# A change to a kernel

A Trainium2 kernel in raw Bass. Each change is traced through the code before it is run; then its result is given, and at the end why.

## The inputs

From the reference program:

~~~python
D_MODEL = 1024
BATCH = 1
SEQ = 1024
DEPTH = 2
DEC_BATCH = 8
DEC_SEQ = 1
PAST_LEN = 8192
PAGE_SIZE = 128
N_EVEN = (DEPTH + 1) // 2
N_ODD = DEPTH // 2
HG_H = 4
HG_DK = 128
HG_DV = D_MODEL // 2 // HG_H
NSA_H = 8
NSA_DH = D_MODEL // 2 // NSA_H
NSA_KV = 2
NSA_R = NSA_H // NSA_KV
NSA_BLK = 64
NSA_TOPK = 16
NSA_WINDOW = 512
NSA_CMP_HID = NSA_DH
NSA_QB = 128
NSA_Q = NSA_H * NSA_DH
GLA_H = 4
GLA_DK = D_MODEL // 2 // GLA_H
GLA_DV = D_MODEL // GLA_H
GLA_RANK = 16
GLA_TAU = 16.0
CHUNK = 32
D_FF = ((-(-8 * D_MODEL // 3) + 255) // 256) * 256
EPS = 1e-6
NEG = -1e30
TINY = 1e-30
HG_W = 2 * HG_H * HG_DK + 2 * HG_H * HG_DV
NSA_W = NSA_Q + 6 * NSA_KV * NSA_DH + 3 * NSA_H
EVEN_W = HG_W + NSA_W
EVEN_OUT = HG_H * HG_DV + NSA_H * NSA_DH
ODD_W = 2 * GLA_H * GLA_DK + 2 * GLA_H * GLA_DV + GLA_RANK
ODD_OUT = GLA_H * GLA_DV
kernel_name = 'hybrid_hgrn2_nsa_gla_decoder_step'
~~~

The reference program's inputs, by name, type and shape:

~~~text
x_prompt: float32 [1, 1024, 1024]
x_sample: float32 [8, 1, 1024]
cache_nsa_kv: float32 [1, 640, 128, 4, 2, 64]
cache_win_kv: float32 [1, 8, 512, 2, 2, 64]
state_hgrn: float32 [1, 8, 4, 128, 128]
state_gla: float32 [1, 8, 4, 128, 256]
page_table: int32 [8, 64]
w_in_even: float32 [1, 1024, 3352]
hg_lb_logits: float32 [2, 512]
hg_norm: float32 [1, 128]
nsa_cmp_pos: float32 [1, 2, 64, 64]
nsa_cmp_w1: float32 [1, 2, 4096, 64]
nsa_cmp_w2: float32 [1, 2, 64, 64]
w_out_even: float32 [1, 1024, 1024]
w_in_odd: float32 [1, 1024, 3088]
gla_wa2: float32 [1, 16, 512]
gla_ba: float32 [1, 512]
gla_norm: float32 [1, 256]
w_out_odd: float32 [1, 1024, 1024]
norm_mix: float32 [2, 1024]
norm_ffn: float32 [2, 1024]
norm_final: float32 [1024]
ffn_w13: float32 [2, 1024, 5632]
ffn_w2: float32 [2, 2816, 1024]
~~~

## The kernel

This version passes the check below. Parts that the changes do not touch are left out, as marked.

~~~python
from contextlib import ExitStack, contextmanager
import numpy as np
import concourse.bass as bass
from concourse import mybir
F32 = mybir.dt.float32
F32R = mybir.dt.float32r
I32 = mybir.dt.int32
ALU = mybir.AluOpType
ACT = mybir.ActivationFunctionType
AX_X = mybir.AxisListType.X
ds = bass.ds
P = 128
DM = 1024
KT = DM // P
SEQ = 1024
NB = 8
TOK = SEQ + NB
CH = TOK // 3
CHUNKS = [(c, slice(c * CH, (c + 1) * CH)) for c in range(3)]
QT = SEQ // P
PAST = 8192
PAGE = 128
NPG = PAST // PAGE
G, R, DH = 2, 4, 64
ROWS = NB * G * R
BLK = 64
PBLK = SEQ // BLK
SBLK = PAST // BLK
TOPK = 16
WIN = 512
# ... lines 31 to 35 left out
HEADS = 4
# ... lines 37 to 43 left out
        self.sem, self.n, self.reg, self.start, self.per = sem, 0, None, 0, 0
# ... lines 45 to 59 left out
ONE = 1
@contextmanager
def started(nc, sems, more={}):
    for sem in sems:
        nc.gpsimd.sem_inc(sem, ONE + more.get(sem, 0))
    nc.all_engine_barrier()
    with nc.Block() as block:
        yield block
@contextmanager
def phase(nc, label):
    sems = []
    def sem(name):
        sems.append(nc.alloc_semaphore(f"{label}_{name}"))
        return sems[-1]
    with ExitStack() as ctx:
        yield ctx, sem, sems
    nc.clear_and_free_semaphores(sems)
    nc.all_engine_barrier()
def carve(t, off, shape, p0=0, p1=P):
    n = int(np.prod(shape))
    v = t[p0:p1, off:off + n]
    if len(shape) == 1:
        return v
    names = "abcde"[:len(shape)]
    return v.rearrange(f"p ({' '.join(names)}) -> p {' '.join(names)}", **dict(zip(names, shape)))
def alloc(nc, ctx, m):
    m.at_xt = nc.sbuf_base + -nc.sbuf_base % 32
    def sb(name, shape, dt=F32):
        return ctx.enter_context(nc.sbuf_tensor(name, shape, dt))
    m.XT = sb("XT", [P, KT, TOK])
    m.XL = nc.alloc_sbuf_tensor_at("XL", [P, KT, TOK], F32R, offset=m.at_xt)
# ... lines 91 to 103 left out
    m.PS = ctx.enter_context(nc.psum_tensor("PS", [P, 8, 512], F32))
    m.w_in = [ctx.enter_context(nc.semaphore(f"w_in{i}")) for i in range(2)]
    m.wh_ready = [ctx.enter_context(nc.semaphore(f"wh_ready{i}")) for i in range(2)]
    m.wl_ready = [ctx.enter_context(nc.semaphore(f"wl_ready{i}")) for i in range(2)]
    m.w_first = ctx.enter_context(nc.semaphore("w_first"))
    m.x_moved = ctx.enter_context(nc.semaphore("x_moved"))
    m.moves = 0
# ... lines 111 to 116 stand in the diff
    m.t = 2
# ... lines 118 to 121 left out
def mixer_memory(nc, m, label):
# ... lines 123 to 128 stand in the diff
        m.WR = sb("WR", [P, WRN])
        m.RAW = carve(m.WR, 0, (2, HK))
        m.WH = nc.alloc_sbuf_tensor_at(f"{label}_WH", [P, 2, HK], F32R, offset=at_w + 4 * 2 * HK)
        m.WL = nc.alloc_sbuf_tensor_at(f"{label}_WL", [P, 2, HK], F32R, offset=at_w + 4 * 4 * HK)
        m.at_ar = nc.sbuf_base + -nc.sbuf_base % 32
        m.AR = sb("AR", [P, ARN])
# ... lines 135 to 137 left out
def output_memory(nc, m, label):
    m.at_ot = nc.sbuf_base + -nc.sbuf_base % 32
    with nc.sbuf_tensor(f"{label}_OT", [P, KT * TOK], F32) as m.OT:
        m.O = carve(m.OT, 0, (KT, TOK))
        yield
def load_tile(sp, m, off, src, i=0, per=0):
    t = m.t + off
    for half in range(2):
        sp.wait_ge(m.wl_ready[half], i * per + t)
        sp.dma_start(m.RAW[:, half], src[:, half * HK:(half + 1) * HK]).then_inc(m.w_in[half], 16)
def split_tile(pool, m, off, i=0, per=0):
    t = m.t + off
    for half in range(2):
# ... lines 151 to 158 left out
    for half in range(2):
# ... lines 160 to 172 left out
def evac_wait(eng, m, off, i=0, per=0):
    for c in range(3):
        eng.wait_ge(m.acc_free[c], i * per + m.t + off + 1)
def acc_wait(eng, m, off, c, i=0, per=0):
# ... lines 177 to 183 left out
    def select(view, op, base, pattern, mult, fill=0.0):
# ... lines 185 to 203 left out
        half = m.cum[:, 1 + lv].rearrange("p (b c h) -> p b c h", b=n, c=2)
# ... lines 205 to 213 left out
def norm_roots(nc, m, SQ, RSTD, d=None):
    with (nc.semaphore("sq_ready") as sq_ready, nc.semaphore("sq_added") as sq_added,
          nc.semaphore("ss_ready") as ss_ready, nc.semaphore("std_ready") as std_ready, ExitStack() as ctx):
        x_in = [ctx.enter_context(nc.semaphore(f"x_in{n}")) for n in range(KT // 2)] if d else []
        block = ctx.enter_context(nc.Block())
# ... lines 219 to 221 left out
            def _(sp):
                load_stream(nc, m, d, sp, x_in)
                sp.wait_ge(x_in[KT // 2 - 1], 32)
            @block.gpsimd
            def _(pool):
                fill_constants(m, pool)
        @block.scalar
        def _(act):
            for k in range(KT):
                if d and k % 2 == 0:
                    act.wait_ge(x_in[k // 2], 16 if k // 2 < KT // 2 - 1 else 32)
                if k >= 2:
                    act.wait_ge(sq_added, k - 1)
                act.activation(SQ[:, k % 2], m.XT[:, k], ACT.Square).then_inc(sq_ready, 1)
            for c, cols in CHUNKS:
                act.wait_ge(ss_ready, c + 1)
                act.activation(RSTD[:, cols], m.PS[:, 5 + c, 0:CH], ACT.Sqrt, bias=EPS, scale=1.0 / DM)\
                   .then_inc(std_ready, 1)
        @block.vector
        def _(dve):
            for k in range(KT):
                dve.wait_ge(sq_ready, k + 1)
                if k == 0:
                    dve.tensor_copy(RSTD, SQ[:, 0]).then_inc(sq_added, 1)
                else:
                    dve.wait_ge(sq_added, k)
                    dve.tensor_tensor(RSTD, RSTD, SQ[:, k % 2], ALU.add).then_inc(sq_added, 1)
            for c, cols in CHUNKS:
                dve.wait_ge(std_ready, c + 1)
                m.dve.chain(dve, dve.reciprocal(RSTD[:, cols], RSTD[:, cols]))
# ... lines 252 to 289 left out
        half, k = x // (KT // 2), x % (KT // 2)
# ... lines 291 to 305 left out
def back_half(nc, m, label, gi, w_out, w13, w2, keep=None, out=None):
    RING = 4
    T1, T2 = 2 * FT, NP2 * KT
    HEAD = ONE + RING
    GROUPS = CHUNKS
    with ExitStack() as mem, phase(nc, label) as (ctx, sem, sems):
        def sb(name, shape, dt):
            return mem.enter_context(nc.sbuf_tensor(f"{label}_{name}", shape, dt))
# ... lines 314 to 329 left out
        o_done, o_added = sem("o_done"), sem("o_added")
        sq_ready, sq_added = sem("sq_ready"), sem("sq_added")
        ss_ready, std_ready, rstd_ready = sem("ss_ready"), sem("std_ready"), sem("rstd_ready")
        x_ready, xh_ready, xl_ready = sem("x_ready"), sem("xh_ready"), sem("xl_ready")
        w_used = sem("w_used")
        silu_ready, h_ready = sem("silu_ready"), sem("h_ready")
# ... lines 336 to 338 left out
        block = ctx.enter_context(started(nc, sems, {q: RING for q in (wl_ready, w_used, silu_ready, h_ready, hl_ready, added)}))
# ... lines 340 to 491 left out
            def hidden(g, i, v):
                act.wait_ge(h_ready, i * 2 + g * FT + v + 1 + HEAD)
                act.activation(HH[:, ds(i * 2 + v, 1)], TMP[:, v:v + 1], ACT.Copy).then_inc(hh_ready, 1)
# ... lines 495 to 540 left out
        def _(dve):
# ... lines 542 to 584 left out
            def scale(g, k):
# ... lines 586 to 644 left out
def project_attention(nc, m, d):
    NT = m.NT
    with (nc.semaphore("n_ready") as n_ready, nc.semaphore("xh_ready") as xh_ready,
          nc.semaphore("xl_ready") as xl_ready, nc.Block() as block):
        @block.sync
        def _(sp):
            with sp.Fori(0, NNSA // 2) as i:
                for u in range(2):
                    load_tile(sp, m, u, d["w_even"][ds(i * 2 + u, 1)].rearrange("n p c -> p (n c)"), i, 2)
            load_tile(sp, m, TGATE, d["w_even"][TGATE])
            for g in range(G):
                half = slice(g * DH, (g + 1) * DH)
                for kv in range(2):
                    sp.dma_start(m.W1D[kv][half], d["w1_dlh"][:, kv]).then_inc(m.w_cmp_in, 16)
                sp.dma_start(m.W2D[half], d["w2_hd"]).then_inc(m.w_cmp_in, 16)
                sp.dma_start(m.PET[half], d["pe_dl"]).then_inc(m.w_cmp_in, 16)
            sp.dma_start(m.NSL, d["nslope"]).then_inc(m.w_cmp_in, 16)
        @block.tensor
        def _(pe):
            mm_chase(pe, m, xl_ready)
            with pe.Fori(0, NNSA // 2) as i:
                for u in range(2):
                    mm_tile(pe, m, 1 + u, i, 2)
        @block.gpsimd
        def _(pool):
            with pool.Fori(0, NNSA // 2) as i:
                for u in range(2):
                    split_tile(pool, m, u, i, 2)
            split_tile(pool, m, TGATE)
        @block.vector
        def _(dve):
            lower_tokens(dve, m, 0, n_ready, xh_ready, xl_ready)
            m.dve.up(dve.memset(m.VCB, 0.0))
            m.dve.chain(dve, dve.memset(m.KCZ, 0.0))
# ... lines 679 to 684 stand in the diff
                        acc_wait(act, m, u, c, i, 2)
                        act.activation(NT[:, ds(i * 2 + u, 1), cols], m.PS[:, c:c + 1, 0:CH], ACT.Copy,
                                       scale=DH ** -0.5).then_inc(m.acc_free[c], 1)
            with act.Fori(0, 3) as i:
# ... lines 689 to 697 left out
def lower_bounds(nc, m, d):
# ... lines 699 to 701 left out
    with nc.semaphore("logits_in") as logits_in, nc.semaphore("exp_ready") as exp_ready, nc.Block() as block:
        @block.sync
        def _(sp):
            sp.dma_start(LG, d["lb"]).then_inc(logits_in, 16)
        @block.vector
        def _(dve):
            dve.wait_ge(logits_in, 16)
            t.chain(dve, dve.tensor_tensor(MX, LG[:, 0], LG[:, 1], ALU.max))
            t.chain(dve, dve.tensor_tensor(LG, LG, MX.unsqueeze(1).to_broadcast([P, 2, HEADS]), ALU.subtract))
            dve.wait_ge(exp_ready, 1)
            t.chain(dve, dve.tensor_tensor(MX, LG[:, 0], LG[:, 1], ALU.add))
            t.chain(dve, dve.reciprocal(MX, MX))
            t.chain(dve, dve.tensor_tensor(m.LB[:, 0], LG[:, 0], MX, ALU.mult))
            t.up(dve.tensor_scalar(m.LB[:, 1], m.LB[:, 0], -1.0, 1.0, ALU.mult, ALU.add))
        after = t.n - 4
        @block.scalar
        def _(act):
            act.wait_ge(t.sem, after)
            act.activation(LG, LG, ACT.Exp).then_inc(exp_ready, 1)
def gate_factor(nc, m, d):
    with (nc.semaphore("n_ready") as n_ready, nc.semaphore("xh_ready") as xh_ready,
          nc.semaphore("xl_ready") as xl_ready, nc.Block() as block):
        @block.sync
        def _(sp):
            load_tile(sp, m, 0, d["w_odd"][0])
        @block.gpsimd
        def _(pool):
            split_tile(pool, m, 0)
            m.pool.up(pool.memset(m.O[0:32, KT - 1, :], 1.0))
        @block.tensor
        def _(pe):
            mm_chase(pe, m, xl_ready)
        @block.vector
        def _(dve):
            lower_tokens(dve, m, 2, n_ready, xh_ready, xl_ready)
        ones_set = m.pool.n
        @block.scalar
        def _(act):
            upper_tokens(act, m, n_ready, xh_ready)
            act.wait_ge(m.pool.sem, ones_set)
            for c, cols in CHUNKS:
                acc_wait(act, m, 0, c)
                act.activation(m.O[0:RANK, KT - 1, cols], m.PS[0:RANK, c, 0:CH], ACT.Copy).then_inc(m.acc_free[c], 1)
    m.t += 1
def linear_attention(nc, m, d, gla, x_back):
    V = GV if gla else P
    VT = V // P
# ... lines 749 to 755 left out
    at = [0]
# ... lines 757 to 766 left out
    LNH = nc.alloc_sbuf_tensor_at("gla_LNH" if gla else "hgrn_LNH", [P, QT, P], F32R,
                                  offset=m.at_ot + 4 * TOK * (HEADS - 1) * VT)
# ... lines 769 to 773 left out
    AS = take(2, P)
# ... lines 775 to 803 left out
    HEAD = ONE + 1
# ... lines 805 to 847 left out
        block = ctx.enter_context(started(nc, sems + [acc_read]))
# ... lines 849 to 1339 left out
def attention_memory(nc, m):
    W = m.WR
# ... lines 1342 to 1381 left out
def prepare_attention(nc, m, d):
    NT = m.NT
    halves = [slice(g * DH, (g + 1) * DH) for g in range(G)]
    with (nc.semaphore("z_ready") as z_ready, nc.semaphore("kv_out") as kv_out,
          nc.semaphore("kh_ready") as kh_ready, nc.semaphore("kl_ready") as kl_ready,
          nc.semaphore("q0_ready") as q0_ready,
          nc.semaphore("h_sum") as h_sum, nc.semaphore("h_ready") as h_ready,
          nc.semaphore("c_sum") as c_sum, nc.semaphore("c_read") as c_read,
          nc.semaphore("rows_out") as rows_out, nc.semaphore("v_turned") as v_turned, nc.semaphore("g_turned") as g_turned, nc.Block() as block):
# ... lines 1391 to 1396 stand in the diff
        @block.gpsimd
        def _(pool):
# ... lines 1399 to 1411 left out
            select(m.WINDOW, WIN, [[-1, WIN + P]], 1, NEG)
# ... lines 1413 to 1418 stand in the diff
            for kv in range(2):
                for g in range(G):
                    half = slice(g * DH, (g + 1) * DH)
                    dve.tensor_tensor(m.KCZ[half, kv, g].rearrange("p (b l) -> p b l", l=BLK),
# ... lines 1423 to 1437 left out
            dve.wait_ge(c_sum, 2)
            dve.tensor_copy(m.KCT, m.PS[:, 2, 0:PBLK]).then_inc(c_read, 1)
# ... lines 1440 to 1491 left out
def attention(nc, m, d):
    assert PBLK <= TOPK
    NT, SS, PT, VN = m.NT, m.SS, m.PT, m.VN
    STEPS = [(g, kind, i) for g in range(G) for kind in range(2) for i in range(QT)]
    NS = len(STEPS)
# ... lines 1497 to 1499 left out
    before = np.cumsum([0] + ngroup).tolist()
# ... lines 1501 to 1504 left out
    with phase(nc, "attention") as (ctx, sem, sems):
# ... lines 1506 to 1508 left out
        bias_ready = sem("bias_ready")
# ... lines 1510 to 1523 left out
        coef_ready = sem("coef_ready")
# ... lines 1525 to 1535 stand in the diff
                    pool.tensor_tensor(m.KHD[1][g][half], NT[halves[g], TKW, 0:SEQ],
                                       m.ones[halves[g], 0:1].to_broadcast([DH, SEQ]), ALU.mult).then_inc(kx_ready, 1)
            pool.wait_ge(kx_ready, 4 + ONE)
            for half in halves:
                pool.tensor_tensor(m.KL[1][0][half], NT[halves[0], TKW, 0:SEQ], m.KHD[1][0][halves[0]].bitcast(F32),
                                   ALU.subtract).then_inc(kx_ready, 1)
            pool.wait_ge(kx_ready, 6 + ONE)
# ... lines 1543 to 1551 stand in the diff
                    if s < 2:
                        pe.wait_ge(ot_read, r * 2 + ONE)
                    pe.wait_ge(s_ready, r * NS + max(s - 1, 0) + ONE)
# ... lines 1555 to 1563 left out
                def turn_probs(s):
                    pe.wait_ge(p_ready, r * NS + s + 1 + ONE)
                    for b in range(ngroup[s]):
# ... lines 1567 to 1570 left out
                                              SS[:, s % 2, j * P:(j + 1) * P], m.ident[:])
# ... lines 1572 to 1577 stand in the diff
                        mm = pe.matmul(m.PS[:, 6 + s % 2, 0:P], PT[:, s % 2, j], VN[:, kind, first_key[s] + j],
# ... lines 1579 to 1582 left out
                pe.wait_ge(o_added, r * NS + ONE)
                for i in range(QT):
                    for g in range(G):
                        c0 = (i * G + g) * 2 * PBLK
# ... lines 1587 to 1592 stand in the diff
                    for i in range(b * 4, b * 4 + 4):
# ... lines 1594 to 1601 stand in the diff
                pe.wait_ge(co_read, r * 2 + 2 + ONE)
                for s in range(NS):
                    if s + 1 < NS:
                        scores(s + 1)
# ... lines 1606 to 1611 stand in the diff
                    for i in range(b * 4, b * 4 + 4):
                        mm = pe.transpose(m.PS[:, b, i % 4 * P:(i % 4 + 1) * P], m.OH[:, i], m.ident[:])
# ... lines 1614 to 1622 stand in the diff
                                   ACT.Copy).then_inc(cpt_read, 1)
                def expo(s):
                    n = ntile[s] * P
                    act.wait_ge(s_ready, r * NS + s + 1 + ONE)
# ... lines 1627 to 1629 left out
                for s in range(NS):
                    if s + 1 < NS:
                        expo(s + 1)
                    for b in range(ngroup[s]):
                        n = before[s] + b
                        act.wait_ge(pt_ready, r * NGR + n + 1 + ONE)
                        act.wait_ge(pv_ready, r * NS + max(s - 1, 0) + ONE)
                        j0, j1 = b * 4, min(b * 4 + 4, ntile[s])
# ... lines 1638 to 1643 stand in the diff
                       .then_inc(q_ready, 1)
                for b in range(2):
                    act.wait_ge(ot_ready, r * 2 + b + 1 + ONE)
                    act.activation(m.O[:, ds(r + HEADS, 1), b * 512:b * 512 + 512], m.PS[:, b:b + 1, :], ACT.Copy)\
                       .then_inc(ot_read, 1)
        @block.vector
        def _(dve):
# ... lines 1651 to 1656 left out
            for g in range(G):
# ... lines 1658 to 1669 stand in the diff
                def score(s):
                    g, kind, i = STEPS[s]
                    n = ntile[s] * P
                    bias = m.AS[:, g, SEQ - n:SEQ] if kind == 0 else m.AW[:, g, WIN + P - n:WIN + P]
# ... lines 1674 to 1676 left out
                for g in range(G):
                    slope = m.NSL[:, ds(r, 1), g:g + 1].rearrange("p a b -> p (a b)")
                    dve.scalar_tensor_tensor(out=m.SC[:, :, g], in0=m.CDIST, scalar=slope, in1=m.CNEG,
                                             op0=ALU.mult, op1=ALU.add).then_inc(bias_ready, 1)
                for g in range(G):
                    slope = m.NSL[:, ds(r, 1), g:g + 1].rearrange("p a b -> p (a b)")
                    dve.wait_ge(s_ready, r * NS + ONE)
                    dve.scalar_tensor_tensor(out=m.AS[:, g], in0=m.DIST, scalar=slope, in1=m.CAUSAL,
                                             op0=ALU.mult, op1=ALU.add).then_inc(bias_ready, 1)
                    dve.scalar_tensor_tensor(out=m.AW[:, g], in0=m.DIST[:, SEQ - WIN - P:SEQ], scalar=slope,
                                             in1=m.WINDOW, op0=ALU.mult, op1=ALU.add).then_inc(bias_ready, 1)
                dve.wait_ge(coef_ready, r * NS * 2 + ONE)
                dve.tensor_copy(m.GR, m.GN.rearrange("p a b r g -> p (a b) r g")[:, :, ds(r, 1), :]
                                .rearrange("p a r g -> p a (r g)").rearrange("p (a b) g -> p a b g", b=3))\
                   .then_inc(bias_ready, 1)
                dve.wait_ge(bias_ready, (r + 1) * 7 + ONE)
                dve.wait_ge(cs_ready, r + 1 + ONE)
                both = m.PS[:, 7, :].rearrange("p (a b h c) -> p a b h c", a=QT, b=G, h=2)
                dve.tensor_tensor(m.SC, m.SC, both[:, :, :, 0], ALU.add).then_inc(cp_step, 1)
                dve.wait_ge(cp_step, r * 10 + 1 + ONE)
                dve.tensor_tensor(m.SC, m.SC, both[:, :, :, 1], ALU.add).then_inc(cp_step, 1)
# ... lines 1698 to 1704 left out
                dve.tensor_reduce(m.RC, m.SC, AX_X, ALU.add).then_inc(cp_step, 1)
# ... lines 1706 to 1708 left out
                dve.reciprocal(m.RC, m.RC).then_inc(cp_step, 1)
                dve.wait_ge(cp_step, r * 10 + 8 + ONE)
# ... lines 1711 to 1716 stand in the diff
                    if b == 1:
                        score_waits(0)
                    dve.tensor_copy(m.OH[:, b * 4:b * 4 + 4], m.PS[:, 6 + b, :].rearrange("p (a b) -> p a b", b=P))\
                       .then_inc(co_read, 1)
                def add(s):
                    g, kind, i = STEPS[s]
                    part = m.OH[:, i, g * DH:(g + 1) * DH]
                    dve.wait_ge(coef_ready, (r * NS + s + 1) * 2 + ONE)
                    dve.wait_ge(pv_ready, r * NS + s + 1 + ONE)
                    if kind == 0:
                        dve.wait_ge(co_read, r * 2 + 2 + ONE)
                    else:
                        dve.wait_ge(o_added, r * NS + s - QT + 1 + ONE)
                    dve.scalar_tensor_tensor(out=part, in0=m.PS[:, 6 + s % 2, g * DH:(g + 1) * DH],
                                             scalar=m.SM[:, s:s + 1], in1=part, op0=ALU.mult, op1=ALU.add)\
# ... lines 1732 to 1738 stand in the diff
                score_waits(1)
                dve.tensor_copy(m.GR2, m.GR[:, :, 1:3]).then_inc(gr_ready, 1)
                score(1)
# ... lines 1742 to 1747 stand in the diff
                    dve.wait_ge(coef_ready, (r * NS + s) * 2 + 1 + ONE)
                    dve.tensor_tensor(m.SM[:, s:s + 1], m.SM[:, s:s + 1], m.GR2[:, i, kind, g:g + 1], ALU.mult)\
# ... lines 1750 to 1759 left out
NBG16 = NB * G
def sample_memory(m):
    W = m.WR
    at = [0]
    def o(*shape, parts=P, t=m.OT):
        v = carve(t, at[0], shape, 0, parts)
        at[0] += int(np.prod(shape))
        return v
    m.SN = o(NNSA, NB)
    m.QM = o(17 * ROWS)
    m.QD = o(G, R, NB)
    m.SD = o(G, 4, NB)
    m.QR = o(ROWS, parts=DH)
    m.GX = o(NB, G * R, parts=24)
# ... lines 1774 to 1780 stand in the diff
    assert at[0] <= 4 * TOK, at[0]
    m.KW = carve(m.AR, 0, (NBG16, WIN // 2))
    m.VW = carve(m.AR, 4096, (NBG16, WIN // P, DH))
    m.SW = carve(m.AR, 8192, (WIN + 1,), 0, ROWS)
# ... lines 1785 to 1798 stand in the diff
    m.RK = carve(W, 144, (NBG16,))
    m.EQ = carve(W, 160, (2, SBLK))
    m.OHS = carve(W, 416, (NB, G, TOPK))
    m.WBJ = carve(W, 672, (2, NB, G, TOPK))
# ... lines 1803 to 1806 left out
    m.BR = carve(W, 1712, (TOPK,), 0, ROWS)
    m.BI = carve(W, 1728, (2, 8, BLK), 0, ROWS)
    m.SL = carve(W, 2752, (TOPK * BLK + 1,), 0, ROWS)
    m.PLT = carve(W, 3780, (8, ROWS))
# ... lines 1811 to 1816 stand in the diff
        table_in, win_in = sem("table_in"), sem("win_in")
        sn_ready = sem("sn_ready")
        pe_step, act_step = sem("pe_step"), sem("act_w")
        gx_ready = sem("gx_ready")
        qm_ready = sem("qm_ready")
# ... lines 1822 to 1827 stand in the diff
            sp.dma_start(C, d["table"]).then_inc(table_in, 16)
            sp.dma_start(m.WD, d["win_dist"]).then_inc(table_in, 16)
# ... lines 1830 to 1835 stand in the diff
        levels_set = m.pool.n
# ... lines 1837 to 1842 stand in the diff
            act.wait_ge(m.pool.sem, levels_set)
            act.activation(m.CR[:], m.LC[:, 0:(LEVELS + 2) * P], ACT.Copy)
            act.wait_ge(pe_step, 4)
            act.activation(m.PWT, m.PS[:, 4, 0:WIN // P * ROWS].rearrange("p (a b) -> p a b", b=ROWS), ACT.Copy)\
               .then_inc(act_step, 1)
        @block.tensor
        def _(pe):
            pe.wait_ge(table_in, 32)
            pe.wait_ge(sn_ready, 1)
# ... lines 1852 to 1884 left out
        def _(dve):
# ... lines 1886 to 1926 left out
            v_new = m.SD[0:DH, :, 3].rearrange("p g b -> p b g").unsqueeze(3).to_broadcast([DH, NB, G, R])
            t.chain(dve, dve.tensor_tensor(m.OWT.rearrange("p (b g r) -> p b g r", b=NB, g=G),
# ... lines 1929 to 2035 stand in the diff
    FETCHED = [g * TOPK + s for g in range(G) for s in range(TOPK - 1)]
    with phase(nc, "select") as (ctx, sem, sems):
# ... lines 2038 to 2047 left out
        pool_in = [sem(f"pool_in{b}") for b in range(NB)]
# ... lines 2049 to 2053 left out
        block = ctx.enter_context(nc.Block())
        def fetch(eng, slots):
            eng.wait_ge(idx_ready, 1)
            for b in range(NB):
                for n in range(0, len(slots), 4):
                    some = slots[n:n + 4]
                    rows = [eng.value_load(m.IDX[0:1, b * (G * TOPK) + slot:b * (G * TOPK) + slot + 1]) for slot in some]
                    for slot, row in zip(some, rows):
                        g, s = divmod(slot, TOPK)
                        half = slice(s % 2 * DH, s % 2 * DH + DH)
                        eng.dma_start(m.KVG[half, b:b + 1, g, s // 2], d["slc"][ds(row, 1), g]
                                      .rearrange("n p c -> p n c"))\
                            .then_inc((pool_in if eng is nc.gpsimd else blocks_in)[b], 16)
        @block.sync
        def _(sp):
            sp.dma_start(m.PTJ, d["block_page"]).then_inc(ptj_in, 16)
            fetch(sp, FETCHED[0:10])
        @block.gpsimd
        def _(pool):
            fetch(pool, FETCHED[20:30])
# ... lines 2074 to 2126 left out
        def _(act):
            act.wait_ge(cs_neg, 2)
            act.activation(m.PCR, m.PCR, ACT.Exp, bias=m.RT[:, 0:1], scale=-1.0, accum_out=m.RT[:, 1:2])\
               .then_inc(ce_ready, 1)
            fetch(act, FETCHED[10:20])
            act.wait_ge(pt_ready, 1)
            act.activation(m.PCTT, m.PS[:, 1, 0:ROWS], ACT.Copy).then_inc(pt_read, 1)
            act.wait_ge(ss_neg, 1)
            act.activation(m.SL, m.SL, ACT.Exp, bias=m.RT[:, 6:7], scale=-1.0, accum_out=m.RT[:, 7:8])\
               .then_inc(se_ready, 1)
            act.wait_ge(pt_ready, 2)
            act.activation(m.PLT, m.PS[:, 4, :].rearrange("p (a b) -> p a b", b=ROWS), ACT.Copy).then_inc(pt_read, 1)
        @block.vector
        def _(dve):
# ... lines 2141 to 2210 left out
            dve.tensor_tensor(m.OT, m.TV, m.PS[0:DH, 5, 0:ROWS], ALU.add).then_inc(ot_ready, 1)
            dve.wait_ge(place_ready, 1)
            t.up(dve.tensor_copy(m.O[:, HEADS:HEADS + R, SEQ:TOK],
# ... lines 2214 to 2219 stand in the diff
        with output_memory(nc, m, "layer0"):
# ... lines 2221 to 2232 stand in the diff
            back_half(nc, m, "back0", 1, d["w_out_even"], d["w13_0"], d["w2_0"], x_mid)
# ... lines 2234 to 2261 left out
def layouts(x_prompt, x_sample, cache_nsa_kv, cache_win_kv, state_hgrn, state_gla, page_table,
# ... lines 2263 to 2271 left out
    hg, at = we[:, :4 * 512], we[:, 4 * 512:]
    q = at[:, :512].reshape(DM, G, R, DH).transpose(0, 2, 1, 3).reshape(DM, 512)
    kv = at[:, 512:512 + 768]
# ... lines 2275 to 2332 left out
    for k, shape in OUTS.items():
# ... lines 2334 to 2338 left out
    kv = r["kv_new"].reshape(G, DH, 6, TOK).transpose(3, 2, 0, 1)
# ... lines 2340 to 2346 left out
~~~

## The check

Each version is built for the chip and then run in the instruction-level simulator with its race detector on. The run must end, and the outputs must be finite and agree with the reference within bounds. A version can fail by a data race, a semaphore race, a deadlock, NaN or inf, wrong values, a read of memory that it has not written, or a refusal by the build. The simulator fills memory that was never written with NaN and refuses most reads of bytes that still belong to an earlier tile. The race detector takes semaphore waits and drains, with what follows from them, as order. Queue order serves between TensorE's matmuls and transposes, except in the row-tile case below; on another engine it does not order a compute instruction's write after an earlier compute instruction's read, whatever the distance. It also counts as data races, when nothing orders them, two engines on one PSUM bank and 32-partition quadrant, reads included; two matmuls from different row tiles of one tiling mode into one bank and quadrant; and two Pool instructions in which different Q7 cores both read or both write the same 16 partitions, the cores being counted from each operand's start partition. A wait on an engine's compute instruction covers its earlier compute instructions. Most reads of SBUF or PSUM bytes last written under another tensor's name are refused, padding included.

## Change 1, to the kernel above

~~~diff
--- before.py
+++ after.py
@@ -111,6 +111,11 @@
     m.acc_ready = [ctx.enter_context(nc.semaphore(f"acc_ready{i}")) for i in range(3)]
     m.acc_free = [ctx.enter_context(nc.semaphore(f"acc_free{i}")) for i in range(3)]
     m.w_cmp_in = ctx.enter_context(nc.semaphore("w_cmp_in"))
+    m.aside = ctx.enter_context(nc.semaphore("aside"))
+    m.tab_in = ctx.enter_context(nc.semaphore("tab_in"))
+    m.w1c_in = ctx.enter_context(nc.semaphore("w1c_in"))
+    m.page_sp = ctx.enter_context(nc.semaphore("page_sp"))
+    m.page_pool = ctx.enter_context(nc.semaphore("page_pool"))
     m.pool = Tally(ctx.enter_context(nc.semaphore("pool_step")))
     m.act = Tally(ctx.enter_context(nc.semaphore("act_step")))
     m.dve = Tally(ctx.enter_context(nc.semaphore("dve_step")))
@@ -123,6 +128,7 @@
     with ExitStack() as ctx:
         def sb(name, shape, dt=F32):
             return ctx.enter_context(nc.sbuf_tensor(f"{label}_{name}", shape, dt))
+        m.at_xh = nc.sbuf_base + -nc.sbuf_base % 32
         m.XH = sb("XH", [P, KT, TOK], F32R)
         at_w = nc.sbuf_base + -nc.sbuf_base % 32
         m.at_wr = at_w
@@ -679,6 +685,9 @@
         @block.scalar
         def _(act):
             upper_tokens(act, m, n_ready, xh_ready)
+            act.wait_ge(xl_ready, KT)
+            act.dma_start(d["xl"], m.XL[:].bitcast(F32)).then_inc(m.aside, 16)
+            act.dma_start(d["xh"], m.XH[:].bitcast(F32)).then_inc(m.aside, 16)
             with act.Fori(0, 2) as i:
                 for u in range(2):
                     for c, cols in CHUNKS:
@@ -1391,6 +1400,14 @@
         @block.sync
         def _(sp):
             sp.dma_start(d["kv_new"], NT[:, TKC:TGATE]).then_inc(kv_out, 16)
+            sp.wait_ge(m.aside, 32)
+            sp.dma_start(m.PTAB, d["pages"]).then_inc(m.tab_in, 16)
+            sp.dma_start(m.W1C, d["w1_c"]).then_inc(m.w1c_in, 16)
+            sp.dma_start(m.PEJ, d["pe_c"]).then_inc(m.w1c_in, 16)
+            for half in HALVES:
+                sp.dma_start(m.W2C[half], d["w2_hd"]).then_inc(m.w1c_in, 16)
+            sp.wait_ge(m.tab_in, 16)
+            fetch_pages(sp, m, d, 0, 0, UNIT // 2, m.page_sp)
             sp.dma_start(d["win_kept"], d["win_rows"][:, 1:, :]).then_inc(rows_out, 16)
             sp.wait_ge(rows_out, 16)
             sp.wait_ge(kv_out, 16)
@@ -1413,6 +1430,8 @@
             select(m.WINDOW, -1, [[1, WIN + P]], -1, NEG)
             select(m.CNEG, 1 - BLK, [[P, QT], [-BLK, PBLK]], 1, NEG)
             select(m.CVALID, 1 - BLK, [[P, QT], [-BLK, PBLK]], 1, 0.0)
+            pool.wait_ge(m.tab_in, 16)
+            fetch_pages(pool, m, d, 0, UNIT // 2, UNIT // 2, m.page_pool)
         @block.vector
         def _(dve):
             dve.wait_ge(m.w_cmp_in, 9 * 16)
@@ -1525,11 +1544,29 @@
         o_added = sem("o_added")
         ot_ready = sem("ot_ready")
         ot_read = sem("ot_read")
+        pool_go = sem("pool_go")
+        bias_sum, bias_ready = sem("bias_sum"), sem("bias_step")
+        h_sum, e_ready, e_step, hs_ready = sem("h_sum"), sem("e_ready"), sem("e_step"), sem("hs_ready")
+        c_sum, c_read = sem("c_sum"), sem("c_read")
         zeroed = m.dve.n + 1
         halves = [slice(g * DH, (g + 1) * DH) for g in range(G)]
+        BURST = {QT + 1: 1, 2 * QT + 1: 2, 3 * QT + 1: 3}
         block = ctx.enter_context(started(nc, sems))
+        @block.sync
+        def _(sp):
+            def fetch(r, n):
+                fetch_pages(sp, m, d, r * UNITS + n, 0, UNIT // 2, m.page_sp, (h_sum, r * UNITS + n + ONE))
+            with sp.Fori(0, R - 1) as r:
+                for n in range(1, UNITS + 1):
+                    fetch(r, n)
+            for n in range(1, UNITS):
+                fetch(R - 1, n)
         @block.gpsimd
         def _(pool):
+            def fetch(r, n):
+                pool.wait_ge(h_sum, r * UNITS + n + ONE)
+                pool.sem_inc(pool_go, 1)
+                fetch_pages(pool, m, d, r * UNITS + n, UNIT // 2, UNIT // 2, m.page_pool)
             pool.wait_ge(kc_ready, 8 + ONE)
             for g in range(G):
                 for half in (halves[g], halves[1 - g]):
@@ -1543,9 +1580,37 @@
             for half in halves:
                 pool.tensor_tensor(m.KL[1][1][half], NT[halves[1], TKW, 0:SEQ], m.KHD[1][1][halves[1]].bitcast(F32),
                                    ALU.subtract).then_inc(kx_ready, 1)
+            with pool.Fori(0, R - 1) as r:
+                for n in range(1, UNITS + 1):
+                    fetch(r, n)
+            for n in range(1, UNITS):
+                fetch(R - 1, n)
         @block.tensor
         def _(pe):
+            pe.wait_ge(m.w1c_in, 64)
+            for j in range(32):
+                for kv, half in enumerate(HALVES):
+                    mm = pe.matmul(m.PS[half, 4 + kv, 0:1], m.W1C[:, kv, j], m.PEJ[:, kv, j:j + 1],
+                                   start=(j == 0), stop=(j == 31))
+            mm.then_inc(bias_sum, 1)
             with pe.Fori(0, R) as r:
+                def hidden(n, bank):
+                    pe.wait_ge(m.page_sp, r * (UNITS * UNIT * 8) + (n + 1) * UNIT * 8)
+                    pe.wait_ge(m.page_pool, r * (UNITS * UNIT * 8) + (n + 1) * UNIT * 8)
+                    for j in range(32):
+                        for kv, half in enumerate(HALVES):
+                            mm = pe.matmul(m.PS[half, bank, 0:P].rearrange("p (a b) -> p a b", b=4),
+                                           m.W1C[:, kv, j], m.PB[:, :, kv, j], start=(j == 0), stop=(j == 31))
+                    mm.then_inc(h_sum, 1)
+                def second(n, bank):
+                    u, hs = n % 2, m.HS.rearrange("p (n g h) -> p g n h", g=G, h=2)
+                    pe.wait_ge(hs_ready, r * UNITS + n + 1 + ONE)
+                    pe.matmul(m.PS[:, bank, 0:P].rearrange("p (g n h) -> p g n h", g=G, h=2), m.W2C[HALVES[0]].rearrange("p a b -> p (a b)"),
+                              hs[HALVES[0]], start=True, stop=True)
+                    for g in range(G):
+                        mm = pe.matmul(m.PS[HALVES[u], bank, P + g * DH:P + (g + 1) * DH], hs[HALVES[1], g],
+                                       m.W2C[HALVES[1], 1], start=True, stop=True)
+                    mm.then_inc(c_sum, 1)
                 def scores(s):
                     g, kind, i = STEPS[s]
                     k0, k1 = first_key[s] * P, (i + 1) * P
@@ -1572,6 +1637,10 @@
                         mm.then_inc(pt_ready, 1)
                 def values(s):
                     g, kind, i = STEPS[s]
+                    if s in BURST:
+                        pe.wait_ge(hs_ready, r * UNITS + BURST[s] + 1 + ONE)
+                    if s - 1 in BURST:
+                        pe.wait_ge(c_read, (r * UNITS + BURST[s - 1] + 1) * 2 + ONE)
                     pe.wait_ge(pt_read, r * NGR + before[s] + ngroup[s] + ONE)
                     pe.wait_ge(o_added, r * NS + max(s - 1, 0) + ONE)
                     for j in range(ntile[s]):
@@ -1587,6 +1656,7 @@
                         mm = pe.matmul(m.PS[:, 7, c0:c0 + 2 * PBLK], m.QS[:, g, i * P:(i + 1) * P],
                                        m.KCS2[:, g].rearrange("p a b -> p (a b)"), start=True, stop=True)
                 mm.then_inc(cs_ready, 1)
+                hidden(0, 6)
                 pe.wait_ge(cp_step, (r + 1) * 10 + ONE)
                 scores(0)
                 for b in range(2):
@@ -1594,8 +1664,11 @@
                         mm = pe.transpose(m.PS[0:DH, 4 + b, i % 4 * P:(i % 4 + 1) * P],
                                           m.PC[:, i].rearrange("p a b -> p (a b)"), m.ident[:])
                     mm.then_inc(cpt_ready, 1)
+                second(0, 7)
                 for b in range(2):
                     pe.wait_ge(cpt_read, r * 2 + b + 1 + ONE)
+                    if b == 1:
+                        pe.wait_ge(c_read, (r * UNITS + 1) * 2 + ONE)
                     for i in range(b * 4, b * 4 + 4):
                         mm = pe.matmul(m.PS[:, 6 + b, i % 4 * P:(i % 4 + 1) * P], m.PCT[:, i], m.VCB, start=True, stop=True)
                     mm.then_inc(co_ready, 1)
@@ -1606,6 +1679,12 @@
                     turn_probs(s)
                     if s >= 1:
                         values(s - 1)
+                    if s in BURST:
+                        pe.wait_ge(o_added, r * NS + s - 1 + ONE)
+                        hidden(BURST[s], 6 + s % 2)
+                    if s - 1 in BURST:
+                        pe.wait_ge(o_added, r * NS + s - 1 + ONE)
+                        second(BURST[s - 1], 6 + s % 2)
                 values(NS - 1)
                 pe.wait_ge(o_added, (r + 1) * NS + ONE)
                 for b in range(2):
@@ -1614,9 +1693,15 @@
                     mm.then_inc(ot_ready, 1)
         @block.scalar
         def _(act):
+            act.wait_ge(bias_ready, 3 + ONE)
             with act.Fori(0, R) as r:
                 act.wait_ge(cp_step, r * 10 + 4 + ONE)
                 act.activation(m.SC, m.SC, ACT.Exp).then_inc(cexp_ready, 1)
+                def falling(n, bank):
+                    act.wait_ge(h_sum, r * UNITS + n + 1 + ONE)
+                    act.wait_ge(hs_ready, r * UNITS + n + ONE)
+                    act.activation(m.CE, m.PS[:, bank, 0:P], ACT.Exp, bias=m.BIA[:, 1:2], scale=-1.0).then_inc(e_ready, 1)
+                falling(0, 6)
                 for b in range(2):
                     act.wait_ge(cpt_ready, r * 2 + b + 1 + ONE)
                     act.activation(m.PCT[:, b * 4:b * 4 + 4], m.PS[0:DH, 4 + b, :].rearrange("p (a b) -> p a b", b=P),
@@ -1638,6 +1723,8 @@
                         act.activation(PT[:, s % 2, j0:j1],
                                        m.PS[:, 4 + n % 2, 0:(j1 - j0) * P].rearrange("p (a b) -> p a b", b=P),
                                        ACT.Copy).then_inc(pt_read, 1)
+                    if s in BURST:
+                        falling(BURST[s], 6 + s % 2)
                 act.wait_ge(qk_ready, (r + 1) * NS + ONE)
                 for g in range(G):
                     act.activation(m.QS[halves[g], g:g + 1], NT[halves[g], ds(r + 1, 1), 0:SEQ], ACT.Copy)\
@@ -1658,12 +1745,34 @@
                 for half in (halves[g], halves[1 - g]):
                     dve.tensor_tensor(m.KCS2[half, g, 1], m.KCT[halves[g]], m.KCS2[halves[g], g, 0].bitcast(F32),
                                       ALU.subtract).then_inc(kc_ready, 1)
+            dve.wait_ge(bias_sum, 1 + ONE)
+            for kv, half in enumerate(HALVES):
+                dve.tensor_copy(m.BIA[half, 0:1], m.PS[half, 4 + kv, 0:1]).then_inc(bias_ready, 1)
+            dve.wait_ge(bias_ready, 2 + ONE)
+            dve.tensor_scalar(m.BIA[:, 1:2], m.BIA[:, 0:1], -1.0, None, ALU.mult).then_inc(bias_ready, 1)
             dve.wait_ge(t.sem, zeroed)
             def pbc(x):
                 return x.unsqueeze(3).to_broadcast([P, QT, G, PBLK])
             def cbc(x):
                 return x.unsqueeze(2).to_broadcast([P, QT, G, PBLK])
             with dve.Fori(0, R) as r:
+                def silu(n, bank):
+                    dve.wait_ge(e_ready, r * UNITS + n + 1 + ONE)
+                    dve.tensor_scalar(m.CE, m.CE, 1.0, None, ALU.add).then_inc(e_step, 1)
+                    dve.wait_ge(e_step, (r * UNITS + n) * 2 + 1 + ONE)
+                    dve.reciprocal(m.CE, m.CE).then_inc(e_step, 1)
+                    dve.wait_ge(e_step, (r * UNITS + n) * 2 + 2 + ONE)
+                    dve.wait_ge(c_sum, r * UNITS + n + ONE)
+                    dve.scalar_tensor_tensor(out=m.HS, in0=m.PS[:, bank, 0:P], scalar=m.BIA[:, 0:1], in1=m.CE,
+                                             op0=ALU.add, op1=ALU.mult).then_inc(hs_ready, 1)
+                def compressed(n, bank):
+                    u, at = n % 2, r * (UNITS // 2 * G) + n // 2 * G
+                    dve.wait_ge(c_sum, r * UNITS + n + 1 + ONE)
+                    dve.tensor_copy(m.KCSX[:, ds(at, G), u * BLK:(u + 1) * BLK],
+                                    m.PS[0:DH, bank, 0:P].rearrange("p (a b) -> p a b", b=BLK)).then_inc(c_read, 1)
+                    dve.tensor_copy(m.VCSX[HALVES[u], ds(at, G)],
+                                    m.PS[HALVES[u], bank, P:2 * P].rearrange("p (a b) -> p a b", b=DH))\
+                       .then_inc(c_read, 1)
                 def score_waits(s):
                     dve.wait_ge(qk_ready, r * NS + s + 1 + ONE)
                     dve.wait_ge(pt_ready, r * NGR + (before[s - 1] if s else 0) + ONE)
@@ -1711,6 +1820,8 @@
                 dve.tensor_tensor(m.RC, m.RC, m.GR[:, :, 0], ALU.mult).then_inc(cp_step, 1)
                 dve.wait_ge(cp_step, r * 10 + 9 + ONE)
                 dve.tensor_tensor(m.PC[:, :, :, 0:PBLK], m.SC, pbc(m.RC), ALU.mult).then_inc(cp_step, 1)
+                silu(0, 6)
+                compressed(0, 7)
                 for b in range(2):
                     dve.wait_ge(co_ready, r * 2 + b + 1 + ONE)
                     dve.wait_ge(ot_ready, r * 2 + ONE)
@@ -1732,7 +1843,7 @@
                        .then_inc(o_added, 1)
                 def invert(s):
                     dve.wait_ge(p_ready, r * NS + s + 1 + ONE)
-                    if s + 2 < NS:
+                    if s + 2 < NS and s not in BURST and s - 1 not in BURST:
                         score_waits(s + 2)
                     dve.reciprocal(m.SM[:, s:s + 1], m.SM[:, s:s + 1]).then_inc(coef_ready, 1)
                 score(0)
@@ -1742,6 +1853,12 @@
                 for s in range(NS):
                     g, kind, i = STEPS[s]
                     invert(s)
+                    if s in BURST:
+                        silu(BURST[s], 6 + s % 2)
+                    if s - 1 in BURST:
+                        compressed(BURST[s - 1], 6 + s % 2)
+                    if s in BURST or s - 1 in BURST:
+                        score_waits(s + 2)
                     if s + 2 < NS:
                         score(s + 2)
                     dve.wait_ge(gr_ready, r + 1 + ONE)
@@ -1774,7 +1891,6 @@
     m.GS = o(3, parts=ROWS)
     m.CT = o(C_END)
     m.OWT = o(ROWS, parts=DH)
-    m.HS = o(2, 2, G, BLK, parts=DH)
     m.RT = o(16, parts=ROWS)
     m.S16 = o(2, NBG16, parts=ROWS)
     m.DG = o(ROWS, parts=ROWS)
@@ -1785,14 +1901,8 @@
     m.BW = carve(m.AR, 8192 + 520, (WIN,), 0, ROWS)
     m.WD = carve(m.AR, 8192 + 1552, (WIN,), 0, ROWS)
     m.PWT = carve(m.AR, 8192 + 1040, (WIN // P, ROWS))
-    m.PB = carve(m.AR, 0, (2, NPG // 2, 2, 32, 4))
     m.KCS = carve(m.AR, 16384, (NBG16, SBLK), 0, DH)
     m.VCS = carve(W, 5632, (NBG16, DH))
-    m.W1C = carve(W, 0, (2, 32, DH))
-    m.PEJ = carve(W, 4096, (2, 32))
-    m.W2C = carve(W, 4160, (2, DH), 0, DH)
-    m.BIA = carve(W, 4288, (2,), 0, DH)
-    m.PTAB = carve(W, 4296, (NB * NPG,), 0, 1).bitcast(I32)
     m.KVG = carve(m.AR, 0, (NB, G, TOPK // 2, P))
     m.PCR = carve(W, 0, (SBLK,), 0, ROWS)
     m.IMP = carve(W, 128, (NBG16,))
@@ -1811,6 +1921,35 @@
     m.PCTT = carve(W, 4292, (ROWS,))
     m.OT = carve(W, 4356, (ROWS,), 0, DH)
     m.TV = carve(W, 4420, (ROWS,), 0, DH)
+HALVES = [slice(kv * DH, (kv + 1) * DH) for kv in range(2)]
+UNIT = NPG // 2
+UNITS = NB * 2 // R
+def compress_memory(nc, m):
+    m.PB = carve(nc.alloc_sbuf_tensor_at("cmp_PB", [P, UNIT * 256], F32, offset=m.at_xh), 0, (UNIT, 2, 32, 4))
+    X = nc.alloc_sbuf_tensor_at("cmp_X", [P, KT * TOK], F32, offset=m.at_xt)
+    at = [0]
+    def o(*shape, parts=P):
+        v = carve(X, at[0], shape, 0, parts)
+        at[0] += int(np.prod(shape))
+        assert at[0] <= KT * TOK
+        return v
+    m.W1C = o(2, 32, DH)
+    m.KCSX = o(NBG16, SBLK, parts=DH)
+    m.VCSX = o(NBG16, DH)
+    m.PEJ = o(2, 32)
+    m.W2C = o(2, DH)
+    m.HS = o(G * BLK)
+    m.CE = o(P)
+    m.PTAB = o(NB * NPG, parts=1).bitcast(I32)
+    m.BIA = o(2)
+def fetch_pages(eng, m, d, unit, first, count, sem, before=None):
+    for n in range(first, first + count, 4):
+        pages = [eng.value_load(m.PTAB[0:1, ds(unit * UNIT + (n + k), 1)]) for k in range(4)]
+        if n == first and before is not None:
+            eng.wait_ge(*before)
+        for k in range(4):
+            eng.dma_start(m.PB[:, n + k:n + k + 1].rearrange("p n a b c -> p n (a b c)"),
+                          d["cmp"][ds(pages[k], 1)].rearrange("n p c -> p n c")).then_inc(sem, 16)
 def sample_window(nc, m, d):
     C = m.CT
     with phase(nc, "window") as (ctx, sem, sems):
@@ -1822,6 +1961,7 @@
         sw_ready = sem("sw_ready")
         pw_ready = sem("pw_ready")
         pt_ready = sem("pt_ready")
+        kc_moved, x_back = sem("kc_moved"), sem("x_back")
         block = ctx.enter_context(nc.Block())
         @block.sync
         def _(sp):
@@ -1830,6 +1970,10 @@
             sp.wait_ge(sn_ready, 1)
             sp.dma_start(m.KW, d["win_k"]).then_inc(win_in, 16)
             sp.dma_start(m.VW, d["win_v"]).then_inc(win_in, 16)
+            sp.dma_start(m.XH[:].bitcast(F32), d["xh"]).then_inc(x_back, 16)
+            sp.wait_ge(kc_moved, 2)
+            sp.dma_start(m.XL[:].bitcast(F32), d["xl"]).then_inc(x_back, 16)
+            sp.wait_ge(x_back, 32)
         @block.gpsimd
         def _(pool):
             fill_levels(m, pool)
@@ -1837,6 +1981,9 @@
         @block.scalar
         def _(act):
             act.activation(m.SN, m.NT[:, :, SEQ:TOK], ACT.Copy).then_inc(sn_ready, 1)
+            act.wait_ge(sn_ready, 1)
+            act.activation(m.KCS, m.KCSX, ACT.Copy).then_inc(kc_moved, 1)
+            act.activation(m.VCS, m.VCSX, ACT.Copy).then_inc(kc_moved, 1)
             act.wait_ge(sw_ready, 1)
             act.activation(m.SW, m.SW, ACT.Exp, bias=m.RT[:, 0:1], scale=-1.0, accum_out=m.RT[:, 1:2])\
                .then_inc(act_step, 1)
@@ -1929,107 +2076,6 @@
                                            m.PS[0:DH, 6, 0:ROWS].rearrange("p (b g r) -> p b g r", b=NB, g=G),
                                            v_new, ALU.mult))
             t.chain(dve, dve.tensor_tensor(m.OWT, m.OWT, m.PS[0:DH, 5, 0:ROWS], ALU.add))
-def sample_compress(nc, m, d):
-    HALF = NPG // 2
-    HEAD = ONE + 2
-    with phase(nc, "compress") as (ctx, sem, sems):
-        tab_in, w_in = sem("tab_in"), sem("w_cmp_in")
-        page_in = [sem(f"page_in{u}") for u in range(2)]
-        pool_in = [nc.alloc_semaphore(f"compress_pool_in{u}") for u in range(2)]
-        pool_go = sem("pool_go")
-        bias_sum, bias_ready = sem("bias_sum"), sem("bias_ready")
-        h_sum = sem("h_sum")
-        h_ready = sem("h_ready")
-        c_sum = sem("c_sum")
-        c_read = sem("c_read")
-        block = ctx.enter_context(started(nc, sems + 2 * [h_sum, h_ready, c_sum]))
-        def fetch(eng, b, u, first, count):
-            for n in range(first, first + count, 4):
-                pages = [eng.value_load(m.PTAB[0:1, ds(b * NPG + (n + k + u * HALF), 1)]) for k in range(4)]
-                for k in range(4):
-                    if n == first and k == 0 and eng is not nc.gpsimd:
-                        eng.wait_ge(h_sum, b * 2 + u - 1 + HEAD)
-                    eng.dma_start(m.PB[:, u, n + k:n + k + 1].rearrange("p n a b c -> p n (a b c)"),
-                                  d["cmp"][ds(pages[k], 1)].rearrange("n p c -> p n c"))\
-                        .then_inc((pool_in if eng is nc.gpsimd else page_in)[u], 16)
-        @block.sync
-        def _(sp):
-            sp.dma_start(m.PTAB, d["pages"]).then_inc(tab_in, 16)
-            sp.dma_start(m.W1C, d["w1_c"]).then_inc(w_in, 16)
-            sp.dma_start(m.PEJ, d["pe_c"]).then_inc(w_in, 16)
-            sp.dma_start(m.W2C, d["w2_hd"]).then_inc(w_in, 16)
-            sp.wait_ge(tab_in, 16 + ONE)
-            with sp.Fori(0, NB) as b:
-                for u in range(2):
-                    fetch(sp, b, u, 0, 12)
-        @block.gpsimd
-        def _(pool):
-            pool.wait_ge(tab_in, 16 + ONE)
-            with pool.Fori(0, NB) as b:
-                for u in range(2):
-                    pool.wait_ge(h_sum, b * 2 + u - 1 + HEAD)
-                    pool.sem_inc(pool_go, 1)
-                    fetch(pool, b, u, 12, 12)
-        @block.tensor
-        def _(pe):
-            pe.wait_ge(w_in, 48 + ONE)
-            for kv in range(2):
-                for j in range(32):
-                    mm = pe.matmul(m.PS[0:DH, 7, kv:kv + 1], m.W1C[:, kv, j], m.PEJ[:, kv, j:j + 1],
-                                   start=(j == 0), stop=(j == 31))
-            mm.then_inc(bias_sum, 1)
-            with pe.Fori(0, NB) as b:
-                for u in range(2):
-                    pe.wait_ge(page_in[u], b * (20 * 16) + 20 * 16 + ONE)
-                    pe.wait_ge(pool_in[u], b * (12 * 16) + 12 * 16)
-                    pe.wait_ge(h_ready, b * 4 + (u - 1) * 2 + HEAD)
-                    for kv in range(2):
-                        for j in range(32):
-                            mm = pe.matmul(m.PS[0:DH, u * 2 + kv, 0:P].rearrange("p (a b) -> p a b", b=4),
-                                           m.W1C[:, kv, j], m.PB[:, u, :, kv, j], start=(j == 0), stop=(j == 31))
-                    mm.then_inc(h_sum, 1)
-                for u in range(2):
-                    pe.wait_ge(h_ready, b * 4 + u * 2 + 2 + HEAD)
-                    pe.wait_ge(c_read, b * 4 + u * 2 + ONE)
-                    pe.matmul(m.PS[:, 4, 0:P], m.W2C.rearrange("p a b -> p (a b)"), m.HS[:, u, 0].rearrange("p a b -> p (a b)"),
-                              start=True, stop=True)
-                    for g in range(G):
-                        mm = pe.matmul(m.PS[u * DH:(u + 1) * DH, 5, g * DH:(g + 1) * DH], m.HS[:, u, 1, g],
-                                       m.W2C[:, 1], start=True, stop=True)
-                    mm.then_inc(c_sum, 1)
-        @block.scalar
-        def _(act):
-            def silu(b, u):
-                act.wait_ge(h_sum, b * 2 + u + 1 + HEAD)
-                act.wait_ge(c_sum, b * 2 + u - 1 + HEAD)
-                for kv in range(2):
-                    act.activation(m.HS[:, u, kv].rearrange("p g (n h) -> p n g h", h=2),
-                                   m.PS[0:DH, u * 2 + kv, 0:P].rearrange("p (n g h) -> p n g h", g=G, h=2),
-                                   ACT.Silu, bias=m.BIA[:, kv:kv + 1]).then_inc(h_ready, 1)
-            act.wait_ge(tab_in, 16 + ONE)
-            for u in range(2):
-                fetch(act, 0, u, 24, 8)
-            act.wait_ge(bias_ready, 1 + ONE)
-            with act.Fori(0, NB - 1) as b:
-                for u in range(2):
-                    silu(b, u)
-                    fetch(act, b + 1, u, 24, 8)
-            for u in range(2):
-                silu(NB - 1, u)
-        @block.vector
-        def _(dve):
-            dve.wait_ge(bias_sum, 1 + ONE)
-            dve.tensor_copy(m.BIA, m.PS[0:DH, 7, 0:2]).then_inc(bias_ready, 1)
-            with dve.Fori(0, NB) as b:
-                for u in range(2):
-                    dve.wait_ge(c_sum, b * 2 + u + 1 + HEAD)
-                    dve.tensor_copy(m.KCS[:, ds(b * G, G), u * BLK:(u + 1) * BLK],
-                                    m.PS[0:DH, 4, 0:P].rearrange("p (a b) -> p a b", b=BLK)).then_inc(c_read, 1)
-                    dve.tensor_copy(m.VCS[u * DH:(u + 1) * DH, ds(b * G, G)],
-                                    m.PS[u * DH:(u + 1) * DH, 5, 0:P].rearrange("p (a b) -> p a b", b=DH))\
-                       .then_inc(c_read, 1)
-    nc.clear_and_free_semaphores(pool_in)
-    nc.all_engine_barrier()
 def sample_select(nc, m, d):
     C = m.CT
     NK = TOPK * BLK
@@ -2214,6 +2260,8 @@
                                  m.PS[:, 7, 0:R * NB].rearrange("p (a b) -> p a b", b=NB)))
 def program(nc, d):
     x_mid = nc.dram_tensor("x_mid", (P, KT, TOK), F32, kind="Internal").ap()
+    d["xh"] = nc.dram_tensor("xh_aside", (P, KT, TOK), F32, kind="Internal").ap()
+    d["xl"] = nc.dram_tensor("xl_aside", (P, KT, TOK), F32, kind="Internal").ap()
     with ExitStack() as ctx:
         m = Memory()
         alloc(nc, ctx, m)
@@ -2221,12 +2269,12 @@
             with mixer_memory(nc, m, "layer0"):
                 attention_memory(nc, m)
                 sample_memory(m)
+                compress_memory(nc, m)
                 norm_roots(nc, m, carve(m.AR, 0, (2, TOK)), m.RSTD[:], d)
                 project_attention(nc, m, d)
                 prepare_attention(nc, m, d)
                 attention(nc, m, d)
                 sample_window(nc, m, d)
-                sample_compress(nc, m, d)
                 sample_select(nc, m, d)
                 lower_bounds(nc, m, d)
                 linear_attention(nc, m, d, False, d["xT"])
~~~

### Trace

1. Hunks in order.
   - `alloc`: five persistent semaphores (`aside`, `tab_in`, `w1c_in`, `page_sp`, `page_pool`).
   - `mixer_memory`: records `at_xh`.
   - `project_attention`: ACT queue DMAs XL and XH to DRAM.
   - `prepare_attention`: SP loads the page table and compression weights; SP and Pool fetch unit 0.
   - `attention`: fetches, bias sums in banks 4 and 5, `hidden`, `second`, `falling`, `silu` and `compressed` in banks 6 and 7, `BURST = {9: 1, 17: 2, 25: 3}`, and a second binding of `bias_ready`.
   - `sample_memory`: compression carves removed; `compress_memory` lays `cmp_PB` over XH and `cmp_X` over XT/XL.
   - `sample_window`: moves KCSX and VCSX, reloads XH and XL.
   - `sample_compress` removed; `program` adds two DRAM tensors.

2. Sizes. `cmp_PB` is 32·256 = 8192 floats, against 8·1032 = 8256 for XH. `cmp_X` adds 4096 + 2048 + 1024 + 64 + 128 + 128 + 128 + 512 + 2 = 8130, within 8256. Both fit.

3. Could the overlay destroy XL or XH before the copies end? ACT waits `xl_ready, KT` and issues two DMAs of 16 each. SP holds PTAB behind `sp.wait_ge(m.aside, 32)`, the full count. Pool's first PB write follows `m.tab_in`, hence `aside`. The projection matmuls finished in the preceding block. The later reload writes under the names XH and XL in full, and `sp.wait_ge(x_back, 32)` ends it. XL overwrites KCSX only after `kc_moved` reaches 2.

4. First reads of the weights. W1C, PEJ and two W2C halves give 4·16 = 64, which `pe.wait_ge(m.w1c_in, 64)` takes whole. PTAB is read after `tab_in` 16. Every new name is written before use.

5. Page counts. Each issuer starts 16 DMAs per unit, so 256 = `UNIT * 8`. At r=0, n=0 PE waits 256 on each semaphore; at r=1, n=2 it waits 1024+768 = 1792; at r=3, n=3 it waits 4096. Fetch loops give units 1..4, 5..8, 9..12, then 13..15. Unit 1 is overwritten into PB at `h_sum` ≥ 2, meaning unit 0's matmuls are complete since the semaphore starts at ONE. The next unit cannot start before PE has met the current totals, so completions of two units never mix.

6. Does rebinding `bias_ready` break the old wait? The name now denotes "bias_step", which gets three preliminary increments. The old `dve.wait_ge(bias_ready, (r + 1) * 7 + ONE)` is 8 at r=0. Values run 4 after the bias, SC 5 and 6, AS0 7, AW0 8; the wait passes before AS1, AW1 and GR are known complete. At r=1 the start is 11 and the wait 15, the same shift. The next reads are of SC, covered by 5 and 6. GR is read at `m.GR[:, :, 0]` after `cp_step` r·10+8, an increment by later DVE instructions, and such a wait covers earlier ones. AS and AW are read by `score`, also after those waits. All increments come from one in-order engine. The wait is weakened but nothing printed depends on the lost part; uses in omitted lines cannot be judged.

7. Bias banks. The two groups go to banks 4 and 5, so `start` clears no shared region. DVE copies after `bias_sum`; PE's next writes there follow `cp_step` 10, after those copies. ACT reads BIA after 3+ONE.

8. Opening of a round. `hidden(0, 6)` follows the previous round's full `o_added`. Its two kv groups share bank 6 but lie in partitions 0–63 and 64–127; zero regions are per bank and quadrant on the Trainium skill's PSUM page, so the interleaved starts are harmless. ACT reads bank 6 after `h_sum`; DVE after `e_ready`; PE reuses it after `hs_ready`. `second(0, 7)` follows `cp_step` 10, so the DVE reads of `both` are finished. The b=1 product into bank 7 waits `c_read` (r·4+1)·2.

9. `second` in one bank: the first matmul uses rows 0–63 with 128 output columns, the next two use rows 64–127 with 64 output columns. Is this the row-tile collision? The shapes are 64×128 and 64×64, so they are different tiling modes; the check's rule names different row tiles of one mode. Columns 0:128 and 128:256 are disjoint, and the g=0 and g=1 pair shares a row tile. The Trainium skill states that matmuls start and complete in program order, so `c_sum` on the last covers all three. This is the riskiest PSUM access, closed on mode.

10. Burst at s=9. `hidden(1, 7)` waits eight adds, so add(7) has read bank 7. At s=10 `values(9)` waits `hs_ready` for unit 1 before writing bank 7. `second(1, 6)` waits nine adds, so add(8) has left bank 6; `values(10)` waits `c_read` 4+ONE. Bursts 17 and 25 have the same parity. At r=3, s=25 the targets are unit 15.

11. Deadlock? At s=9 ACT runs `expo(10)` before `falling`; score(10) was issued in DVE iteration 8. DVE moves `score_waits(11)` behind `silu`, so PE may finish `hidden` first; scores(11) opens PE's next iteration. `compressed` in DVE iteration 10 needs `second`, which needs add(8). The add calls are in omitted lines; issued as add(s) or add(s-1), add(8) precedes iteration 10. No cycle appears.

12. CE, HS and arithmetic. `falling` waits the earlier `hs_ready`, `silu` waits the earlier `c_sum`, and `e_step` rises by two per unit. CE = exp(-(x+b)); adding 1, inverting and multiplying by x+b gives SiLU. The fused operation has one PSUM tensor input, which is legal. `at` = 4r + 2·(n//2) selects batch 2r + n//2, and u = n % 2 its half. HS is stored (n g h) and read as g n h, matching output order. The stationary slice `hs[HALVES[1], g]` has two free dimensions, 32·2 = 64 columns; a builder objection is possible but not shown.

13. Window. KCS starts at AR 16384, above the printed window carves ending at 10256; ACT writes it after `sn_ready`. VCS at W 5632 against omitted level storage cannot be decided. Removing `sample_compress` removes its own users with its waits. XL and XH are reloaded as F32 through bitcasts, avoiding a DMA cast.

14. No certain fault follows. The riskiest new access is `second` sharing a bank across row tiles, closed by the differing modes and by the `c_sum` and `c_read` waits. The remaining risks are omitted storage, build checks on the new operands, and the shifted `bias_ready`. The forecast is a pass.

Verdict before the run: it passes the check (chance of passing: 66 in 100).

### Result

The version was refused by the build.

~~~text
AssertionError: matmul: the stationary operand (lhsT) lowers to [[8256, 64], [4, 32], [1, 2]], which must be a [K, M] pattern with exactly one free dimension (got 3 dims including the partition dim); slice or rearrange lhsT so its free dims merge (the compiler back end: "RHS AP can only have one free dimension")
  line 2276, in program: attention(nc, m, d)
  line 1588, in attention: @block.tensor
  line 1667, in _: second(0, 7)
  line 1611, in second: mm = pe.matmul(m.PS[HALVES[u], bank, P + g * DH:P + (g + 1) * DH], hs[HALVES[1], g],
~~~

## Trying a fix

Step 12 named this operand and its possible builder objection. In the message, 8256 is the partition step; [4, 32] and [1, 2] are n and h of `hs[HALVES[1], g]`. `silu` can store HS as (g n h), giving each group 64 adjacent columns.

~~~diff
--- before.py
+++ after.py
@@ -1604,10 +1604,10 @@
                     mm.then_inc(h_sum, 1)
                 def second(n, bank):
-                    u, hs = n % 2, m.HS.rearrange("p (n g h) -> p g n h", g=G, h=2)
+                    u = n % 2
                     pe.wait_ge(hs_ready, r * UNITS + n + 1 + ONE)
-                    pe.matmul(m.PS[:, bank, 0:P].rearrange("p (g n h) -> p g n h", g=G, h=2), m.W2C[HALVES[0]].rearrange("p a b -> p (a b)"),
-                              hs[HALVES[0]], start=True, stop=True)
+                    pe.matmul(m.PS[:, bank, 0:P], m.W2C[HALVES[0]].rearrange("p a b -> p (a b)"),
+                              m.HS[HALVES[0]], start=True, stop=True)
                     for g in range(G):
-                        mm = pe.matmul(m.PS[HALVES[u], bank, P + g * DH:P + (g + 1) * DH], hs[HALVES[1], g],
+                        mm = pe.matmul(m.PS[HALVES[u], bank, P + g * DH:P + (g + 1) * DH], m.HS[HALVES[1], g * BLK:(g + 1) * BLK],
                                        m.W2C[HALVES[1], 1], start=True, stop=True)
                     mm.then_inc(c_sum, 1)
@@ -1764,6 +1764,11 @@
                     dve.wait_ge(e_step, (r * UNITS + n) * 2 + 2 + ONE)
                     dve.wait_ge(c_sum, r * UNITS + n + ONE)
-                    dve.scalar_tensor_tensor(out=m.HS, in0=m.PS[:, bank, 0:P], scalar=m.BIA[:, 0:1], in1=m.CE,
-                                             op0=ALU.add, op1=ALU.mult).then_inc(hs_ready, 1)
+                    hid = m.PS[:, bank, 0:P].rearrange("p (n g h) -> p g n h", g=G, h=2)
+                    gate = m.CE.rearrange("p (n g h) -> p g n h", g=G, h=2)
+                    out = m.HS.rearrange("p (g n h) -> p g n h", g=G, h=2)
+                    for g in range(G):
+                        op = dve.scalar_tensor_tensor(out=out[:, g], in0=hid[:, g], scalar=m.BIA[:, 0:1], in1=gate[:, g],
+                                                      op0=ALU.add, op1=ALU.mult)
+                    op.then_inc(hs_ready, 1)
                 def compressed(n, bank):
                     u, at = n % 2, r * (UNITS // 2 * G) + n // 2 * G
~~~

Both stationary slices become 64 adjacent columns, one free dimension, and the key product reads HS in the g n h order it had before. Two vector instructions fill disjoint halves of HS; only the second raises `hs_ready`, so its counts stay, and a wait on it covers the first. The risk is what the refusal hid: the row tiles within `second`, the shifted `bias_ready` and omitted storage. A pass is slightly likelier than not. Chance of passing: 57 in 100.

The patched version passed the check.

The run confirms the repair for the check; the patched version was not run on a chip. It cures the fault: each group's stationary slice becomes 64 adjacent columns. No wait or count changes, and no part of the change is given up, though `silu` now issues two final instructions per unit instead of one. The shifted `bias_ready` count stays as it was; the pass does not prove that its waits cover what they were meant to cover.

## Why change 1 failed

The rule that decides the case comes from the builder's message: lhsT must be a [K, M] pattern whose free dimensions merge into one. A moving operand may keep several, and the preceding matmul was accepted with `hs[HALVES[0]]` in that place.

Before the change, the removed Silu did the reorder as it wrote HS, so that the later matmul's lhsT, `m.HS[:, u, 1, g]`, was contiguous.

On a chip. The build refuses this version, so no program exists and nothing reaches a chip.

The trace in hindsight. Step 12 reached the place and let it go: "a builder objection is possible but not shown." It counted the slice's two free dimensions and 64 columns but neither worked out their steps nor asked what lhsT may be. Step 14 then ranked `second` as riskiest for its shared bank and left this under build checks.

The diff gave the hint. The removed Silu wrote `m.HS[:, u, kv].rearrange("p g (n h) -> p n g h", h=2)`, with the reorder on the writer's side. The change moved it into a matmul's stationary operand. Step 12's remark that the read order matches the output is right but does not make the operand legal.

The row-tile question of step 9 names no second fault that the check finds: the patched version keeps those row tiles and banks, and it passed.

To carry over. For each slice that a matmul takes as lhsT, write out its step and count pairs and check that its free dimensions merge into one, above all where a change moves a permutation from the instruction that writes the buffer to the matmul that reads it.
